# A change to a kernel

A Trainium2 kernel in raw Bass. Each change is traced through the code before it is run; then its result is given, and at the end why.

## The inputs

From the reference program:

~~~python
D_MODEL = 1024
BATCH = 1
SEQ = 256
DEPTH = 1
D_RNN = 1024
RNN_BLOCKS = 16
RNN_BLOCK = D_RNN // RNN_BLOCKS
CONV_W = 4
RGLRU_C = 8.0
N_HEADS = 8
HEAD_DIM = 64
V_DIM = 2 * HEAD_DIM
ATT_QK = N_HEADS * 2 * HEAD_DIM
ATT_V = N_HEADS * V_DIM
Q_BLOCK = 128
N_BRANCH = 2
D_IN = 2 * D_RNN + 2 * ATT_QK + ATT_V + N_BRANCH * D_MODEL
NUM_BUCKETS = 32
MAX_EXACT = NUM_BUCKETS // 2
MAX_DISTANCE = 128
N_EXPERTS = 32
TOP_K = 4
D_FF = D_MODEL
SWIGLU_LIMIT = 7.0
SWIGLU_ALPHA = 1.702
MOE_BLOCK = 128
EPS = 1e-6
NEG_INF = -1e30
kernel_name = 'hybrid_rglru_diffattn_moe_block'
_drawn_inputs = setup_inputs
def setup_inputs(seed: int = 0) -> dict:
    key = jax.random.key(seed)
    ks = jax.random.split(key, 32)
    L = DEPTH
    def nrm(k, shape, scale):
        return jax.random.normal(k, shape, jnp.float32) * scale
    a0 = jax.random.uniform(ks[9], (L, D_RNN), jnp.float32, 0.9, 0.999)
    return {
        'x': nrm(ks[0], (BATCH, SEQ, D_MODEL), 1.0),
        'norm_mix_g': 1.0 + nrm(ks[1], (L, D_MODEL), 0.05),
        'w_in': nrm(ks[2], (L, D_MODEL, D_IN), D_MODEL ** -0.5),
        'conv_w': nrm(ks[3], (L, CONV_W, D_RNN), CONV_W ** -0.5),
        'conv_b': nrm(ks[4], (L, D_RNN), 0.02),
        'w_rg_a': nrm(ks[5], (L, RNN_BLOCKS, RNN_BLOCK, RNN_BLOCK), RNN_BLOCK ** -0.5),
        'b_rg_a': nrm(ks[6], (L, RNN_BLOCKS, RNN_BLOCK), 0.02),
        'w_rg_x': nrm(ks[7], (L, RNN_BLOCKS, RNN_BLOCK, RNN_BLOCK), RNN_BLOCK ** -0.5),
        'b_rg_x': nrm(ks[8], (L, RNN_BLOCKS, RNN_BLOCK), 0.02),
        'lru_lambda': jnp.log(a0) - jnp.log1p(-a0),
        'diff_lambda_q1': nrm(ks[10], (L, HEAD_DIM), 0.1),
        'diff_lambda_k1': nrm(ks[11], (L, HEAD_DIM), 0.1),
        'diff_lambda_q2': nrm(ks[12], (L, HEAD_DIM), 0.1),
        'diff_lambda_k2': nrm(ks[13], (L, HEAD_DIM), 0.1),
        'subln_g': 1.0 + nrm(ks[14], (L, V_DIM), 0.05),
        'rel_bias_table': nrm(ks[15], (NUM_BUCKETS, N_HEADS), 0.3),
        'w_proj_rnn': nrm(ks[16], (L, D_RNN, D_MODEL), D_RNN ** -0.5),
        'w_proj_att': nrm(ks[17], (L, ATT_V, D_MODEL), ATT_V ** -0.5),
        'w_out': nrm(ks[18], (L, D_MODEL, D_MODEL), D_MODEL ** -0.5),
        'norm_ffn_g': 1.0 + nrm(ks[19], (L, D_MODEL), 0.05),
        'w_router': nrm(ks[20], (L, D_MODEL, N_EXPERTS), D_MODEL ** -0.5),
        'b_router': nrm(ks[21], (L, N_EXPERTS), 0.01),
        'w_gate_e': nrm(ks[22], (L, N_EXPERTS, D_MODEL, D_FF), D_MODEL ** -0.5),
        'b_gate_e': nrm(ks[23], (L, N_EXPERTS, D_FF), 0.02),
        'w_up_e': nrm(ks[24], (L, N_EXPERTS, D_MODEL, D_FF), D_MODEL ** -0.5),
        'b_up_e': nrm(ks[25], (L, N_EXPERTS, D_FF), 0.02),
        'w_down_e': nrm(ks[26], (L, N_EXPERTS, D_FF, D_MODEL), D_FF ** -0.5),
        'b_down_e': nrm(ks[27], (L, N_EXPERTS, D_MODEL), 0.02),
        'norm_final_g': 1.0 + nrm(ks[28], (D_MODEL,), 0.05),
    }
def setup_inputs(seed=0):
    import zlib
    import numpy as np
    out = dict(_drawn_inputs(seed))
    spreads = {}
    factors = {'b_rg_a': 20.541,
     'b_rg_x': 14.037,
     'diff_lambda_q1': 4.374,
     'b_gate_e': 6.717,
     'b_up_e': 8.0,
     'b_down_e': 6.354,
     'b_router': 2.73}
    for name, (base, spread) in spreads.items():
        noise = np.random.default_rng([zlib.crc32(name.encode()), seed]).standard_normal(out[name].shape)
        drawn = base * np.exp(spread * noise) if base else spread * noise
        out[name] = __import__('jax').numpy.asarray(drawn.astype(out[name].dtype))
    for name, factor in factors.items():
        out[name] = (out[name] * factor).astype(out[name].dtype)
    return out
~~~

## The kernel

This version passes the check below. Parts that the changes do not touch are left out, as marked.

~~~python
import math
from contextlib import ExitStack
import numpy as np
import concourse.bass as bass
from concourse import mybir
F32 = mybir.dt.float32
BF16 = mybir.dt.bfloat16
I32 = mybir.dt.int32
ALU = mybir.AluOpType
ACT = mybir.ActivationFunctionType
AX_X = mybir.AxisListType.X
P = 128
D = 1024
KC = D // P
T = 256
TT = T // P
# ... lines 17 to 19 left out
RB = 64
NBUCKET = 32
NE = 32
TOPK = 4
JB = 64
JOBS = 48
MORE = JOBS - NE
AHEAD = 5
BODY = 2
# ... lines 29 to 31 left out
CH = 512
HALF = CH // 2
NQ = 2
HEAD_ROWS = 32
# ... lines 36 to 48 left out
COLUMN = {"xr": 0, "gr": D, "q": 2 * D, "k": 3 * D, "v": 4 * D, "g0": 5 * D, "g1": 6 * D}
# ... lines 50 to 63 left out
PIECES = [(0, CH, CH), (0, 0, CH), (1, 0, CH), (1, CH, 3 * P), (1, CH + 3 * P, P)]
# ... lines 65 to 114 left out
def hybrid_block(nc, A, out):
    with ExitStack() as ctx:
# ... lines 117 to 124 left out
        arena = sb("arena", [P, 12, 2048])
# ... lines 126 to 168 left out
        r_mask, r_gate = rt(320, TT, NE), rt(384, TT, NE)
        r_max, r_nmx, r_ngt, r_need = rt(448, TT, 8), rt(464, TT), rt(466, TT), rt(468, TT)
        r_sum, r_inv = rt(470, TT), rt(472, TT)
        novf, novf3, ends, starts = (arena[0:3 * NE if n else NE, 11, 480 + n:481 + n] for n in range(4))
        extra, bodies = arena[0:1, 11, 484:485], arena[0:1, 11, 485:486]
        under = arena[0:1, 11, 486:486 + MORE // (2 * BODY)]
        owork, late_rows = arena[0:3 * NE, 11, 64:64 + MORE], arena[0:3 * NE, 11, 192:192 + 2 * MORE]
        table = arena[0:3 * NE, 11, 512:512 + T]
        ident = sb("ident", [P, P])
        ones = sb("ones", [P, T])
        iota_slot = sb("iota_slot", [P, 2 * JB])
        iota_job = sb("iota_job", [3 * NE, JOBS])
        ecol = sb("ecol", [NE, 1])
# ... lines 182 to 197 left out
        jobi = sb("jobi", [1, 64], I32)
        scv = sc[:, :, :].rearrange("p a n -> p (a n)")
        bpart = scv.bitcast(BF16).rearrange("p (m n) -> p m n", m=3)
        tri = wm[:, 0:P]
# ... lines 202 to 204 left out
        jcol = columns[:, 0:TT * JOBS].rearrange("p (t n) -> p t n", t=TT)
        gcol = columns[:, TT * JOBS:2 * TT * JOBS].rearrange("p (t n) -> p t n", t=TT)
        both_columns = columns[:, 0:2 * TT * JOBS].rearrange("p (g t n) -> p g t n", g=2, t=TT)
        ohj = sp[:, :, :].rearrange("p a n -> p (a n)")[:, 0:JOBS]
# ... lines 209 to 211 left out
        last = [ctx.enter_context(nc.psum_tensor(f"bank{i}", [P, 512], F32)) for i in (6, 7)]
        bank = edge + [two[:, n, :] for two in both for n in range(2)] + last
# ... lines 214 to 271 left out
        dve_order = sem("dve_order")
# ... lines 273 to 292 left out
        def _(eng):
            eng.dma_start(hn[:, 0, :], A["x"][0, 0:P, :]).then_inc(x_loaded[0], 16)
            eng.dma_start(gain[:, :], A["norm_mix_g"].rearrange("l (c p) -> (l c) p", p=P)).then_inc(s["gain_then_block_21_loaded"], 16)
            for b in (0, 2, 1, 3):
                rows, col = b // 2 * CH, COLUMN["xr"] + b % 2 * CH
# ... lines 298 to 330 left out
            for g, name in enumerate(["w_rg_a", "w_rg_x"]):
                for half in range(2):
                    src = A[name][0].rearrange("(n b) c d -> b c n d", b=2)[half]
                    rows = half ^ g
# ... lines 335 to 350 left out
            def expert_load(m, slot, q, expert):
                if m == "w_down_e":
                    rows = D // NQ
# ... lines 354 to 375 left out
            for b, place in ((1, query_12), (3, query_22)):
                rows, col = b // 2 * CH, COLUMN["q"] + CH
# ... lines 378 to 393 left out
            def block_load(j, b):
                m = BLOCKED[j]
                w = A[{"prnn": "w_proj_rnn", "patt": "w_proj_att"}[m] if j >= 4 else "w_in"][0]
                rows, col = b // 2 * CH, (COLUMN[m] if j < 4 else 0) + b % 2 * CH
# ... lines 398 to 413 left out
            for copy in range(3):
                rows = slice(copy * NE, (copy + 1) * NE)
# ... lines 416 to 521 left out
            def load_quarters(i, x, expert, used, early):
                for q in range(NQ):
# ... lines 524 to 526 left out
                    first, last = q * KQ + 2, KC - 1 if q else KQ
# ... lines 528 to 546 left out
            more = eng.value_load(jobi[0:1, JOBS + 1:JOBS + 2], min_val=5, max_val=9)
# ... lines 548 to 552 left out
            first = expert_of(more * (2 * BODY) + 2 * AHEAD)
# ... lines 554 to 558 left out
            for q in range(NQ):
                place_free(more, AHEAD, 4, q)
                rows = A["w_down_e"][0][first, q * CH:(q + 1) * CH, :].rearrange("a (p k) n -> p (a k) n", p=P)
# ... lines 562 to 565 left out
            for h in range(2):
                for q in range(NQ):
                    rows = A["w_down_e"][0][second, q * CH:(q + 1) * CH, h * CH:(h + 1) * CH].rearrange("a (p k) n -> p (a k) n", p=P)
# ... lines 569 to 583 left out
        def _(eng):
# ... lines 585 to 617 left out
        def _(eng):
# ... lines 619 to 636 left out
            eng.activation(xr_quarters[2], quarters(xr_bank[0]), ACT.Copy).then_inc(s["unit_out"], 1)
# ... lines 638 to 662 left out
            eng.activation(xr_quarters[0], quarters(xr_bank[2]), ACT.Copy).then_inc(s["unit_out"], 6)
# ... lines 664 to 666 left out
            eng.activation(part_one, bank[2][:, :], ACT.Copy).then_inc(s["unit_out"], 1)
            eng.wait_ge(s["unit_done"], unit("v", 3) + 1)
            eng.activation(part_five, bank[5][:, :], ACT.Copy).then_inc(s["unit_out"], 7)
# ... lines 670 to 681 left out
            eng.activation(query_quarters[2], quarters(query_bank[0]), ACT.Copy, scale=HD ** -0.5).then_inc(s["unit_out"], 1)
# ... lines 683 to 695 left out
            eng.activation(query_quarters[0], quarters(query_bank[2]), ACT.Copy, scale=HD ** -0.5).then_inc(s["unit_out"], 6)
# ... lines 697 to 706 left out
            def weights_out(h):
# ... lines 708 to 710 left out
                eng.activation(wT[:, :], bank[6][:, 0:384], ACT.Copy).then_inc(s["weights_out"], 1)
# ... lines 712 to 742 left out
            eng.activation(bpart, brow_tops, ACT.Copy).then_inc(s["bias_row_terms"], 1)
# ... lines 744 to 763 left out
            for copy in range(3):
                rows = slice(copy * NE, (copy + 1) * NE)
# ... lines 766 to 768 left out
            eng.activation(out_part, out_bank[0][:, :], ACT.Copy, scale=0.5).then_inc(s["unit_out"], 1)
            eng.wait_ge(s["merged"], 4)
            for n, (t, lo, wide) in enumerate(PIECES):
# ... lines 772 to 774 left out
                if n in (0, 2):
                    eng.wait_ge(s["ffn_turned"], n + 1)
                    eng.activation(xT[:, lo // P:(lo + wide) // P, t * P:(t + 1) * P], quarters(turned_bank[n]), ACT.Copy
# ... lines 778 to 780 left out
                eng.activation(by_step(x2p[:, t, :])[:, :, lo // KC:(lo + wide) // KC],
                               columns_of(part), ACT.Copy).then_inc(s["residual_copied"], 1)
            eng.activation(st[:, 0, 0:1], ones[:, 0:1], ACT.Exp)
            for t in range(TT):
# ... lines 785 to 795 stand in the diff
                    eng.wait_ge(job["gate_ready"], n)
                    eng.activation(sg, gm, ACT.Sigmoid, scale=SWIGLU_ALPHA).then_inc(job["sigmoid"], 1)
                def activation_out(b):
                    eng.wait_ge(job["activation_turned"], it * (2 * BODY) + (2 * i + b + 2))
                    eng.activation(avT[b], quarters(bank[0 if b else 3]), ACT.Copy).then_inc(job["activation_out"], 1)
                def output_out(b):
                    ps = bank[1 if b else 3]
                    eng.wait_ge(job["down_done"], it * (2 * BODY) + (2 * i + b + 1))
                    eng.activation(ys[1 - b][JB:P], ps[JB:P, :], ACT.Copy
                                   ).then_inc(job["output_half_out"], 1)
                    eng.activation(ys[b][0:JB], ps[0:JB, :], ACT.Copy
                                   ).then_inc(job["output_out"], 1)
                sigmoid(0)
                activation_out(0)
                sigmoid(1)
                eng.wait_ge(job["scatter_turned"], it * BODY + (i + 2))
# ... lines 812 to 823 stand in the diff
            one_pair(turns, 1, False)
            def last_output(h):
                eng.wait_ge(job["down_done"], turns * (2 * BODY) + (4 + h))
                eng.activation(ys[0][JB:P, h * HALF:(h + 1) * HALF], bank[3 if h else 1][JB:P, 0:HALF], ACT.Copy
                               ).then_inc(job["output_out"], 1)
            def final_square(t, h, n):
                eng.wait_ge(job["scattered"], turns * (4 * BODY) + (6 + 4 * h + 2 * t))
# ... lines 831 to 849 left out
        def _(eng):
            count = [0]
            def link(ins):
                count[0] += 1
                ins.then_inc(dve_order, 1)
                eng.wait_ge(dve_order, count[0])
# ... lines 856 to 874 left out
            first, second = hT[:, :, 0:P], hT[:, :, P:T]
# ... lines 876 to 882 left out
            eng.tensor_tensor(xr_12[:, 0:2], xr_12[:, 0:2], xr_11[:, 0:2], ALU.subtract).then_inc(s["sums_ready"], 1)
            eng.wait_ge(s["low_half_then_late_tables_loaded"], 16)
            eng.tensor_tensor(xr_12[:, 2:KQ], xr_12[:, 2:KQ], xr_11[:, 2:KQ], ALU.subtract).then_inc(s["sums_ready"], 1)
            eng.wait_ge(s["token_then_query_sums_ready"], 1)
            eng.tensor_tensor(token_sums[1], token_sums[0], first[:, 0:KQ], ALU.subtract).then_inc(s["token_then_query_sums_ready"], 1)
# ... lines 888 to 892 left out
            eng.tensor_tensor(token_sums[2], first[:, 0:KQ], second[:, 0:KQ], ALU.subtract).then_inc(s["token_then_query_sums_ready"], 1)
            eng.wait_ge(s["unit_done"], xr_done(0))
            eng.wait_ge(s["sums_ready"], 4)
            eng.tensor_tensor(xr_11, xr_two, xr_11, ALU.subtract).then_inc(s["sums_ready"], 1)
            eng.tensor_tensor(token_sums[3], first[:, KQ:KC], token_sums[1], ALU.subtract).then_inc(s["token_then_query_sums_ready"], 1)
            eng.wait_ge(s["unit_done"], xr_done(2))
            eng.tensor_tensor(xr_21, xr_21, xr_two, ALU.subtract).then_inc(s["sums_ready"], 1)
            _, xr_q12, xr_q21, xr_q22 = xr_quarters
# ... lines 901 to 922 left out
            eng.tensor_tensor(weight_sums[0], high[:, 0:KQ], low[:, 0:KQ], ALU.subtract).then_inc(s["sums_ready"], 1)
            xr_part(6, xr_q12, xr_q12, 4)
            for n in range(4):
                if n == 1:
                    xr_part(5, xr_q21, xr_q21, 5)
                if n == 2:
                    eng.wait_ge(s["sums_ready"], SUMS_OF_XR + 1)
                    eng.tensor_tensor(weight_sums[1], high[:, KQ:KC], weight_sums[0], ALU.subtract).then_inc(s["sums_ready"], 1)
                    eng.wait_ge(s["unit_out"], 7)
                if n == 3:
                    eng.wait_ge(s["unit_done"], xr_done(6))
                    eng.wait_ge(s["sums_ready"], SUMS_OF_XR + 2)
                    eng.tensor_tensor(weight_sums[3], low[:, KQ:KC], weight_sums[1], ALU.subtract).then_inc(s["sums_ready"], 1)
# ... lines 936 to 948 left out
            eng.tensor_tensor(weight_sums[2], high[:, KQ:KC], high[:, 0:KQ], ALU.subtract).then_inc(s["sums_ready"], 1)
# ... lines 950 to 968 left out
            eng.tensor_tensor(query_one, query_12, query_11, ALU.subtract).then_inc(s["token_then_query_sums_ready"], 1)
# ... lines 970 to 985 left out
            for n in range(2):
                link(eng.tensor_tensor(lamv[:, 2 * n, :], lamv[:, 2 * n, :], lamv[:, 2 * n + 1, :], ALU.mult))
                eng.reduce_sum(lam[:, n:n + 1], lamv[:, 2 * n, :], AX_X).then_inc(s["lambda_sums_ready"], 1)
# ... lines 989 to 991 left out
            eng.tensor_tensor(query_two, query_22, query_one, ALU.subtract).then_inc(s["token_then_query_sums_ready"], 1)
# ... lines 993 to 996 left out
            _, query_q12, query_q21, query_q22 = query_quarters
# ... lines 998 to 1006 left out
            def block_sum(j, n):
                b11, b12, b21, b22 = blocks_at[j]
                one, two, three, four = sums_at[j]
                if n == 0:
                    eng.wait_ge(block_loaded[0], 16 * (j + 2))
                    eng.wait_ge(block_loaded[1], 16 * (j + 2))
                    ins = eng.tensor_tensor(one, b12, b11, ALU.subtract)
                if n == 1:
                    eng.wait_ge(block_loaded[3], 16 * (j + 2))
                    if j > 0:
                        eng.wait_ge(s["unit_done"], block_done(j - 1, 4 if j == 5 else 2))
                    else:
                        eng.wait_ge(s["unit_done"], q_done(4))
                    eng.wait_ge(s["sums_ready"], block_sums(j, 1))
                    ins = eng.tensor_tensor(two, b22, one, ALU.subtract)
                if n == 2:
                    if j > 0:
                        eng.wait_ge(s["unit_done"], block_done(j - 1, (0, 1, 1, 1, 6, 3)[j]))
                    else:
                        eng.wait_ge(s["parts_ready"], PARTS_OF_VALUE)
                    eng.wait_ge(s["sums_ready"], block_sums(j, 2))
                    ins = eng.tensor_tensor(three, two, b11, ALU.subtract)
                if n == 3:
                    eng.wait_ge(block_loaded[2], 16 * (j + 2))
                    if j > 0:
                        eng.wait_ge(s["unit_done"], block_done(j - 1, 3))
                    else:
                        eng.wait_ge(s["unit_done"], q_done(5))
                    if j == 4:
                        eng.wait_ge(s["unit_done"], block_done(3, 6))
                    if j == 5:
                        eng.wait_ge(s["unit_done"], block_done(4, 5))
                    ins = eng.tensor_tensor(four, b21, two, ALU.subtract)
                ins.then_inc(s["sums_ready"], 1)
            def block_part(j, n):
                if n == 0 or n == 2 and j < 4:
                    return
                _, q12, q21, q22 = block_quarters[j]
                done = {1: 0, 2: 1, 3: 1, 4: 2, 5: 3, 6: 4}[n]
                eng.wait_ge(s["unit_done"], block_done(j, n))
                if n == 1:
                    eng.wait_ge(s["unit_out"], block_out(j, 1))
                    if j > 0:
                        eng.wait_ge(s["scan_ready"], 1)
                    if j == 5:
                        eng.wait_ge(s["prnn_gated"], 4)
                else:
                    eng.wait_ge(s["parts_ready"], block_parts(j, done))
                ps = quarters(block_bank(j, n))
                if n == 2:
                    gated(j, 0, ps)
                    return
                out, part = {1: (q12, q21), 3: (q22, q12), 4: (q22, q22), 5: (q21, q12), 6: (q12, q12)}[n]
                eng.tensor_tensor(out, part, ps, ALU.add).then_inc(s["parts_ready"], 1)
                if j >= 4 and n > 3:
                    eng.wait_ge(s["parts_ready"], block_parts(j, n - 1))
                    quarter = {4: 3, 5: 2, 6: 1}[n]
                    gated(j, quarter, block_quarters[j][quarter])
# ... lines 1065 to 1074 left out
            def token_sum(j, n):
                ready, base = (s["rnn_ready"], 1) if j == 4 else (s["att_ready"], 4)
                first, second = block_tokens[j][:, :, 0:P], block_tokens[j][:, :, P:T]
# ... lines 1078 to 1148 left out
            def bias_rest(n):
                m, rows = n // 2, slice(0, (2 - n % 2) * NE)
# ... lines 1151 to 1185 left out
            block_part(4, 1)
            block_sum(4, 3)
            eng.wait_ge(s["unit_out"], block_out(2, 2))
            eng.wait_ge(s["tanh_ready"], 2)
            block_part(4, 2)
# ... lines 1191 to 1193 left out
            eng.wait_ge(s["heads_std"], 1)
            eng.reciprocal(orr, orr).then_inc(s["heads_scaled"], 1)
# ... lines 1196 to 1212 stand in the diff
            token_sum(5, 3)
            eng.wait_ge(s["unit_out"], block_out(3, 2))
# ... lines 1215 to 1219 left out
            block_part(5, 1)
            block_part(5, 2)
# ... lines 1222 to 1243 left out
            def expert_onehot(b, n):
                eng.tensor_scalar(ohb[b], ones[:, 0:JB], ohj[:, n], None, ALU.mult).then_inc(job["expert_onehot"], 1)
# ... lines 1246 to 1280 left out
            def slots_in(t):
                eng.tensor_tensor(jcol[:, t, 0:NE], slot_place[t], r_mask[:, t, :], ALU.mult
                                  ).then_inc(s["slot_columns_ready"], 1)
# ... lines 1284 to 1340 left out
            input_in(0, low_banks[1], job["input_low"], 2, 2)
            eng.wait_ge(job["gathered_high"], 1)
# ... lines 1343 to 1357 stand in the diff
                link(eng.tensor_reduce(r_sum[:, t:t + 1], r_exp[:, t, :], AX_X, ALU.add))
                link(eng.reciprocal(r_inv[:, t:t + 1], r_sum[:, t:t + 1]))
# ... lines 1360 to 1393 stand in the diff
                def gate_in(b):
                    eng.wait_ge(job["gate_done"], n + (b + 1))
                    eng.tensor_scalar(gm, bank[0][:, :], LIMIT, None, ALU.min).then_inc(job["gate_clamped"], 1)
                    eng.wait_ge(job["gate_clamped"], n + (b + 1))
                    eng.wait_ge(job["sigmoid"], n + (b + 1))
                    eng.tensor_tensor(gm, gm, sg, ALU.mult).then_inc(job["gate_ready"], 1)
                def up_in(b):
                    eng.wait_ge(job["up_done"], n + (b + 1))
                    eng.tensor_scalar(uc, bank[1][:, :], LIMIT, -LIMIT, ALU.min, ALU.max).then_inc(job["up_clamped"], 1)
                    eng.wait_ge(job["gate_ready"], n + (b + 2))
                    eng.wait_ge(job["up_clamped"], n + (b + 1))
                    eng.wait_ge(job["activation_turned"], n + (b + 1))
                    eng.scalar_tensor_tensor(out=av, in0=uc, scalar=1.0, in1=gm, op0=ALU.add, op1=ALU.mult
                                             ).then_inc(job["activation"], 1)
                gate_in(0)
                up_in(0)
                expert_onehot(1, column(1))
                eng.wait_ge(job["scatter_turned"], it * BODY + (i + 1))
                first = iota_slot[:, :].rearrange("p (a b) -> p a b", a=2)
                for t in range(TT):
                    blocks = selw[:, t, :].rearrange("p (a b) -> p a b", a=3)
                    eng.tensor_scalar(blocks[:, 0:3:2, :], first, jcol[:, t, column(0)], gcol[:, t, column(0)],
                                      ALU.is_equal, ALU.mult)
                    ins = eng.tensor_scalar(blocks[:, 1, :], iota_slot[:, 0:JB], jcol[:, t, column(1)],
                                            gcol[:, t, column(1)], ALU.is_equal, ALU.mult)
                ins.then_inc(job["weighted_selection"], 1)
                if another:
                    eng.wait_ge(job["gathered_high"], it * BODY + (i + 1))
                    for t in range(TT):
                        ins = select(t, [column(2), column(3)])
# ... lines 1424 to 1437 stand in the diff
            one_pair(turns, 1, False)
            def last_output(h):
                eng.wait_ge(job["down_done"], turns * (2 * BODY) + (4 + h))
                eng.tensor_copy(ys[1][0:JB, h * HALF:(h + 1) * HALF], bank[3 if h else 1][0:JB, 0:HALF]
# ... lines 1442 to 1458 left out
        def _(eng):
# ... lines 1460 to 1466 left out
            eng.transpose(bank[7][:, 0:KC], gain[:, :], ident[0:KC, 0:KC]).then_inc(s["rows_turned"], 1)
# ... lines 1468 to 1513 left out
            eng.transpose(bank[7][:, 0:NV], pv[:, :], ident[0:NV, 0:NV]).then_inc(s["rows_turned"], 1)
# ... lines 1515 to 1524 left out
            first, second, low, high = hT[:, :, 0:P], hT[:, :, P:T], value_low, value_high
# ... lines 1526 to 1545 left out
            for n in range(KC // 2):
# ... lines 1547 to 1551 left out
                for b in range(2):
                    c = 2 * CONV_ORDER[n] + b
                    for g, turned in enumerate((xcT, xcS)):
                        for half in range(2):
                            rows = slice((half ^ g) * RB, (half ^ g) * RB + RB)
# ... lines 1557 to 1593 left out
            def block_product(j, n):
                u = unit(BLOCKED[j], n)
                ps = block_bank(j, n)
                b11, _, b21, b22 = blocks_at[j]
# ... lines 1598 to 1651 left out
            def turn_weights(h):
# ... lines 1653 to 1657 left out
                eng.transpose(bank[6][:, 2 * P:3 * P], wm[:, P:2 * P], ident[:, :]).then_inc(s["weights_turned"], 1)
# ... lines 1659 to 1688 left out
            for n in range(4):
                rows = slice(n * HEAD_ROWS, (n + 1) * HEAD_ROWS)
# ... lines 1691 to 1706 left out
            def out_last(h, between={}):
                _, lo, wide = PIECES[3 + h]
# ... lines 1709 to 1739 left out
            def slots_first():
                eng.wait_ge(s["triangle_ready"], 2)
                eng.wait_ge(s["mask_ready"], 1)
                eng.matmul(slot_place[0], tri, r_mask[:, 0, :], start=True, stop=True).then_inc(s["slots_done"], 1)
# ... lines 1744 to 1758 left out
            def keep_busy():
                for _ in range(2):
                    eng.matmul(bank[1][:, :], ones[:, 0:JB].bitcast(BF16), ones[:, :].bitcast(BF16), start=True, stop=True)
# ... lines 1762 to 1788 left out
            eng.wait_ge(s["residual_copied"], 2)
            gather_two(0, 0)
# ... lines 1791 to 1797 stand in the diff
            eng.wait_ge(job["selection"], 1)
            eng.wait_ge(s["residual_copied"], len(PIECES))
            gather_two(0, 1).then_inc(s["first_gathered"], 1)
            gather_two(1, 1).then_inc(job["gathered_low"], 1)
            def quarter_used(last):
# ... lines 1803 to 1812 stand in the diff
                    b = h ^ swap
                    ins = eng.matmul(ps[b * JB:(b + 1) * JB, :], lhsT, w[:, h * CH:(h + 1) * CH], **flags)
                return ins
            def block_of(turned, k):
                return turned[:, k % 4, (k // 4) * JB:(k // 4 + 1) * JB]
            def contraction(it, i, x, b, ps, q, between={}):
                w = ring[pair_slot(i, x)]
                if (i, x, q) == (0, 3, 1):
                    eng.wait_ge(s["fourth_then_early_quarter_loaded"], 32)
                if (i, x) == (0, 7):
                    eng.wait_ge(quarter_loaded[1][q], 16)
                eng.wait_ge(half_loaded[pair_slot(i, x)][q], pair_turn(it, i, x))
                if (i, x) in ((0, 6), (0, 7), (1, 3)):
                    eng.wait_ge(s["steps_ahead_loaded"], 16 * 7)
                for k in range(q * KQ, (q + 1) * KQ):
                    for work in between.get(k, ()):
                        work(ins)
                    step = w[:, k, :]
                    if i == 0 and x in step_apart and step_apart[x][0] == k:
                        eng.wait_ge(s["last_steps_loaded" if k else "first_steps_loaded"], 32)
                        step = step_apart[x][1]
                    ins = pair(ps, xgT[:, k, b * JB:(b + 1) * JB], step, start=(k == 0), stop=False)
                ins.then_inc(job["half_used"], 1)
            def down(it, i, x, b, ps, q):
# ... lines 1837 to 1840 left out
                eng.wait_ge(half_loaded[pair_slot(i, x)][q], pair_turn(it, i, x))
# ... lines 1842 to 1846 left out
            def turn_activation(ps):
                for c in range(4):
                    ins = eng.transpose(ps[:, c * P:(c + 1) * P], every_fourth(av, c), ident[:, :])
# ... lines 1850 to 1888 stand in the diff
                w = ring[pair_slot(1, 4)]
                for k in steps:
                    if k % KQ == 0:
                        eng.wait_ge(last_down_loaded[0][k // KQ], 16)
                    if k % KQ == 2:
                        eng.wait_ge(half_loaded[pair_slot(1, 4)][k // KQ], pair_turn(turns, 1, 4))
                    for part in range(2):
                        eng.matmul(halves(bank[3])[part * JB:(part + 1) * JB], block_of(avT[0], k),
# ... lines 1897 to 1905 left out
            def last_half(h, steps):
                w = ring[pair_slot(1, 5)]
                for k in steps:
                    if k % 2 == 0:
                        eng.wait_ge(last_pieces[h][k // 2], (16 if k < KQ else 32) if h == 0 else
                                    32 if k < KQ else pair_turn(turns, 1, 5))
# ... lines 1912 to 1917 left out
            def scatter_last(h):
                for t in range(TT):
                    for part in range(2):
# ... lines 1921 to 1927 stand in the diff
                eng.wait_ge(job["gate_clamped"], jobs + 1)
                contraction(it, i, 2, 1, bank[0], 0)
                eng.wait_ge(job["activation"], jobs + 1)
                turn_activation(bank[3])
                if not another:
                    add_residual(0, 1)
                contraction(it, i, 2, 1, bank[0], 1)
# ... lines 1935 to 1938 left out
                contraction(it, i, 3, 1, bank[1], 0)
                eng.wait_ge(job["weighted_selection"], pairs + 1)
                eng.wait_ge(job["activation_out"], jobs + 1)
                for h in range(2):
                    for t in range(TT):
                        ins = eng.transpose(bank[3][:, (2 * h + t) * P:(2 * h + t + 1) * P],
                                            selw[:, t, h * JB:h * JB + P], ident[:, :])
                ins.then_inc(job["scatter_turned"], 1)
                if not another:
# ... lines 1948 to 1953 stand in the diff
                else:
# ... lines 1955 to 1957 left out
                if another:
                    eng.wait_ge(job["selection"], pairs + 2)
# ... lines 1960 to 1969 stand in the diff
                    last_first_bias()
                eng.wait_ge(job["activation_out"], jobs + 2)
                if not another:
# ... lines 1973 to 1985 left out
                for q in range(NQ):
                    down(it, i, 5, 1, bank[1], q)
                add_bias(1, 2, bank[1], "down_done", 1)
                if another:
                    eng.wait_ge(job["input_low"], pairs + 2)
                    for t in range(TT):
# ... lines 1992 to 1997 stand in the diff
                            eng.wait_ge(job["output_out"], jobs + 2)
                        eng.matmul(bank[4 + 2 * t + h][:, :], scat[:, h, t, :], ys[h], start=(i == 0),
                                   stop=True, skip_group_check=True).then_inc(job["scattered"], 1)
                if another:
                    for q in range(NQ):
                        eng.wait_ge(job["input_high" if q else "input_low"], pairs + 2)
                        contraction(it, i, 6, 0, bank[0], q)
                    eng.wait_ge(job["expert_onehot"], jobs + 3)
                    add_bias(0, 0, bank[0], "gate_done")
# ... lines 2007 to 2013 stand in the diff
            one_pair(turns, 1, False)
# ... lines 2015 to 2033 left out
~~~

## The check

Each version is built for the chip and then run in the instruction-level simulator with its race detector on. The run must end, and the outputs must be finite and agree with the reference within bounds. A version can fail by a data race, a semaphore race, a deadlock, NaN or inf, wrong values, a read of memory that it has not written, or a refusal by the build. The simulator fills memory that was never written with NaN and refuses most reads of bytes that still belong to an earlier tile.

## Change 1, to the kernel above

~~~diff
--- before.py
+++ after.py
@@ -785,11 +785,7 @@
                 exps_of_logits(t)
             eng.activation(st[:, 0, 1:2], ones[:, 0:1], ACT.Sigmoid)
             eng.activation(table[2 * NE:3 * NE], ones[2 * NE:3 * NE, 0:T], ACT.Copy)
-            eng.wait_ge(s["table_turned"], 1)
-            eng.activation(table[0:2 * NE], bank[3][0:2 * NE, 0:T], ACT.Copy).then_inc(s["table_out"], 1)
-            eng.wait_ge(s["job_table_ready"], 1)
-            turns = eng.value_load(jobi[0:1, JOBS:JOBS + 1], min_val=7, max_val=11)
-            def one_pair(it, i, another=True):
+            def one_pair(it, i, another=True, first=False):
                 def sigmoid(b):
                     n = it * (2 * BODY) + (2 * i + b + 1)
                     eng.wait_ge(job["gate_clamped"], n)
@@ -812,12 +808,17 @@
                 eng.activation(scat, bank[3][:, :].rearrange("p (h t n) -> p h t n", h=2, t=TT), ACT.Copy
                                ).then_inc(job["scatter_ready"], 1)
                 activation_out(1)
+                if first:
+                    eng.wait_ge(s["table_turned"], 1)
+                    eng.activation(table[0:2 * NE], bank[6][0:2 * NE, 0:T], ACT.Copy).then_inc(s["table_out"], 1)
                 output_out(0)
                 if another:
                     output_out(1)
                 else:
                     eng.activation(st[:, 0, 2:3], ones[:, 0:1], ACT.Sqrt)
-            one_pair(0, 0)
+            one_pair(0, 0, first=True)
+            eng.wait_ge(s["job_table_ready"], 1)
+            turns = eng.value_load(jobi[0:1, JOBS:JOBS + 1], min_val=7, max_val=11)
             with eng.Fori(0, turns) as it:
                 for i in range(1, BODY + 1):
                     one_pair(it, i)
@@ -1196,17 +1197,17 @@
             block_part(4, 3)
             block_sum(5, 0)
             block_part(4, 4)
-            block_sum(5, 1)
-            block_sum(5, 2)
             for n in range(4):
                 two = slice(2 * n, 2 * n + 2)
                 eng.wait_ge(s["heads_summed"], n + 5)
                 eng.scalar_tensor_tensor(out=yaT[:, two, :], in0=oT[:, two, :], scalar=lam[:, 6:7],
                                          in1=halves(bank[2 + n]), op0=ALU.mult, op1=ALU.mult
                                          ).then_inc(s["att_ready"], 1)
-            block_part(4, 5)
+            block_sum(5, 1)
             token_sum(5, 0)
             token_sum(5, 1)
+            block_sum(5, 2)
+            block_part(4, 5)
             block_sum(5, 3)
             token_sum(5, 2)
             block_part(4, 6)
@@ -1343,15 +1344,6 @@
             input_in(1, bank[3], job["input_high"])
             for t in range(TT):
                 slots_in(t)
-            eng.wait_ge(s["counts_done"], 1)
-            total = bank[1][0:NE, 0:1]
-            link(eng.tensor_scalar(novf, total, float(JB), None, ALU.is_gt))
-            for b in range(2, T // JB):
-                ins = eng.scalar_tensor_tensor(out=novf, in0=total, scalar=float(b * JB), in1=novf, op0=ALU.is_gt,
-                                               op1=ALU.add)
-                if b < T // JB - 1:
-                    link(ins)
-            ins.then_inc(s["overflow_ready"], 1)
             for t in range(TT):
                 eng.wait_ge(s["route_exps"], t + 1)
                 link(eng.tensor_tensor(r_exp[:, t, :], r_exp[:, t, :], r_mask[:, t, :], ALU.mult))
@@ -1360,34 +1352,44 @@
                 eng.tensor_scalar(gcol[:, t, 0:NE], r_exp[:, t, :], r_inv[:, t:t + 1], None, ALU.mult
                                   ).then_inc(s["weight_ready"], 1)
             link(eng.memset(late_rows, 0.0))
-            eng.wait_ge(s["ends_done"], 1)
-            eng.tensor_copy(extra, bank[2][0:1, 1:2])
-            eng.tensor_copy(novf3, bank[2][0:3 * NE, 2:3])
-            link(eng.tensor_copy(ends, bank[2][0:3 * NE, 0:1]))
-            link(eng.tensor_tensor(starts, ends, novf3, ALU.subtract))
-            more = iota_job[0:3 * NE, 0:MORE]
-            link(eng.tensor_scalar(owork, more, ends, None, ALU.is_lt))
-            link(eng.scalar_tensor_tensor(out=ohj[0:3 * NE, NE:JOBS], in0=more, scalar=starts, in1=owork, op0=ALU.is_ge,
-                                          op1=ALU.mult))
-            slot_rows, gate_rows, block_rows = (slice(n * NE, (n + 1) * NE) for n in range(3))
-            eng.tensor_copy(late_rows[slot_rows, 0:MORE], ohj[slot_rows, NE:JOBS])
-            eng.tensor_copy(late_rows[gate_rows, MORE:2 * MORE], ohj[gate_rows, NE:JOBS])
-            link(eng.tensor_scalar(owork[block_rows], more[block_rows], starts[block_rows], -float(JB), ALU.subtract, ALU.mult))
-            eng.scalar_tensor_tensor(out=late_rows[block_rows, 0:MORE], in0=owork[block_rows], scalar=-float(JB),
-                                     in1=ohj[block_rows, NE:JOBS], op0=ALU.add, op1=ALU.mult).then_inc(s["jobs_ready"], 1)
-            tens = iota_job[0:1, 0:MORE].rearrange("p (a b) -> p a b", b=2 * BODY)[:, :, 0]
-            link(eng.tensor_scalar(under, tens, extra, None, ALU.is_lt))
-            link(eng.tensor_reduce(bodies, under, AX_X, ALU.add))
-            for n in range(2):
-                eng.tensor_scalar(jobi[0:1, JOBS + n:JOBS + n + 1], bodies, float(((NE - 4) // (2 * BODY), NE // (2 * BODY) - AHEAD // 2 - 1)[n]), None, ALU.add)
-            eng.wait_ge(s["late_columns_done"], 1)
-            eng.tensor_copy(both_columns[:, :, :, NE:JOBS],
-                            bank[2][:, 0:2 * TT * MORE].rearrange("p (t g n) -> p g t n", t=TT, g=2))
-            eng.tensor_copy(jobi[0:1, 0:JOBS], bank[2][0:1, 256:256 + JOBS]).then_inc(s["job_table_ready"], 1)
+            def overflowing():
+                eng.wait_ge(s["counts_done"], 1)
+                total = bank[7][0:NE, 0:1]
+                link(eng.tensor_scalar(novf, total, float(JB), None, ALU.is_gt))
+                for b in range(2, T // JB):
+                    ins = eng.scalar_tensor_tensor(out=novf, in0=total, scalar=float(b * JB), in1=novf, op0=ALU.is_gt,
+                                                   op1=ALU.add)
+                    if b < T // JB - 1:
+                        link(ins)
+                ins.then_inc(s["overflow_ready"], 1)
+            def late_jobs():
+                eng.wait_ge(s["ends_done"], 1)
+                eng.tensor_copy(extra, bank[4][0:1, 1:2])
+                eng.tensor_copy(novf3, bank[4][0:3 * NE, 2:3])
+                link(eng.tensor_copy(ends, bank[4][0:3 * NE, 0:1]))
+                link(eng.tensor_tensor(starts, ends, novf3, ALU.subtract))
+                more = iota_job[0:3 * NE, 0:MORE]
+                link(eng.tensor_scalar(owork, more, ends, None, ALU.is_lt))
+                link(eng.scalar_tensor_tensor(out=ohj[0:3 * NE, NE:JOBS], in0=more, scalar=starts, in1=owork, op0=ALU.is_ge,
+                                              op1=ALU.mult))
+                tens = iota_job[0:1, 0:MORE].rearrange("p (a b) -> p a b", b=2 * BODY)[:, :, 0]
+                link(eng.tensor_scalar(under, tens, extra, None, ALU.is_lt))
+                link(eng.tensor_reduce(bodies, under, AX_X, ALU.add))
+                for n in range(2):
+                    eng.tensor_scalar(jobi[0:1, JOBS + n:JOBS + n + 1], bodies, float(((NE - 4) // (2 * BODY), NE // (2 * BODY) - AHEAD // 2 - 1)[n]), None, ALU.add)
+                slot_rows, gate_rows, block_rows = (slice(n * NE, (n + 1) * NE) for n in range(3))
+                eng.tensor_copy(late_rows[slot_rows, 0:MORE], ohj[slot_rows, NE:JOBS])
+                eng.tensor_copy(late_rows[gate_rows, MORE:2 * MORE], ohj[gate_rows, NE:JOBS])
+                link(eng.tensor_scalar(owork[block_rows], more[block_rows], starts[block_rows], -float(JB), ALU.subtract, ALU.mult))
+                eng.scalar_tensor_tensor(out=late_rows[block_rows, 0:MORE], in0=owork[block_rows], scalar=-float(JB),
+                                         in1=ohj[block_rows, NE:JOBS], op0=ALU.add, op1=ALU.mult).then_inc(s["jobs_ready"], 1)
+            def late_jobs_in():
+                eng.wait_ge(s["late_columns_done"], 1)
+                eng.tensor_copy(both_columns[:, :, :, NE:JOBS],
+                                bank[5][:, 0:2 * TT * MORE].rearrange("p (t g n) -> p g t n", t=TT, g=2))
+                eng.tensor_copy(jobi[0:1, 0:JOBS], bank[5][0:1, 256:256 + JOBS]).then_inc(s["job_table_ready"], 1)
             eng.sem_inc(job["gate_ready"], 1)
-            eng.wait_ge(s["job_table_ready"], 1)
-            turns = eng.value_load(jobi[0:1, JOBS:JOBS + 1], min_val=7, max_val=11)
-            def one_pair(it, i, another=True):
+            def one_pair(it, i, another=True, first=False):
                 n = it * (2 * BODY) + 2 * i
                 def column(m):
                     return bass.ds(n + m, 1)
@@ -1424,14 +1426,22 @@
                     ins.then_inc(job["selection"], 1)
                 gate_in(1)
                 up_in(1)
+                if first:
+                    overflowing()
                 if another:
                     for q in range(NQ):
                         eng.wait_ge(job["gathered_high" if q else "gathered_low"], it * BODY + (i + 2))
                         input_in(q, bank[2], job["input_high" if q else "input_low"])
                         if q == 0:
+                            if first:
+                                late_jobs()
                             eng.wait_ge(job["down_done"], n + 1)
                             expert_onehot(0, column(2))
-            one_pair(0, 0)
+                            if first:
+                                late_jobs_in()
+            one_pair(0, 0, first=True)
+            eng.wait_ge(s["job_table_ready"], 1)
+            turns = eng.value_load(jobi[0:1, JOBS:JOBS + 1], min_val=7, max_val=11)
             with eng.Fori(0, turns) as it:
                 for i in range(1, BODY + 1):
                     one_pair(it, i)
@@ -1791,7 +1801,6 @@
             gather_two(1, 0)
             gather(1, bank[3], 0)
             eng.matmul(slot_place[1], ones[:, 0:P], r_mask[:, 0, :], start=True, stop=False)
-            keep_busy()
             eng.wait_ge(s["mask_ready"], 2)
             eng.matmul(slot_place[1], tri, r_mask[:, 1, :], start=False, stop=True).then_inc(s["slots_done"], 1)
             keep_busy()
@@ -1803,10 +1812,10 @@
                 last.then_inc(s["first_quarters_used"], 1)
             def gather_rest(_):
                 gather(1, bank[3], 1).then_inc(job["gathered_high"], 1)
-            def counts(_):
                 eng.wait_ge(job["input_low"], 1)
+            def counts():
                 for t in range(TT):
-                    ins = eng.matmul(bank[1][0:NE, 0:1], r_mask[:, t, :], ones[:, 0:1], start=(t == 0), stop=(t == TT - 1))
+                    ins = eng.matmul(bank[7][0:NE, 0:1], r_mask[:, t, :], ones[:, 0:1], start=(t == 0), stop=(t == TT - 1))
                 ins.then_inc(s["counts_done"], 1)
             def pair(ps, lhsT, w, swap=0, **flags):
                 for h in range(2):
@@ -1850,39 +1859,35 @@
                 ins.then_inc(job["activation_turned"], 1)
             def late_columns():
                 for t in range(TT):
-                    eng.matmul(bank[2][:, 2 * t * MORE:2 * (t + 1) * MORE], table[:, t * P:(t + 1) * P], late_rows,
+                    eng.matmul(bank[5][:, 2 * t * MORE:2 * (t + 1) * MORE], table[:, t * P:(t + 1) * P], late_rows,
                                start=True, stop=True)
-                eng.matmul(bank[2][0:1, 256:256 + JOBS], ecol[:, :], ohj[0:NE, :], start=True, stop=True
+                eng.matmul(bank[5][0:1, 256:256 + JOBS], ecol[:, :], ohj[0:NE, :], start=True, stop=True
                            ).then_inc(s["late_columns_done"], 1)
             eng.sem_inc(job["activation_turned"], 1)
             eng.sem_inc(job["scatter_turned"], 1)
             eng.wait_ge(s["first_input"], 1)
-            contraction(0, 0, 0, 0, bank[0], 0, {2: (quarter_used, gather_rest, counts)})
+            contraction(0, 0, 0, 0, bank[0], 0, {2: (quarter_used, gather_rest)})
             eng.wait_ge(job["input_high"], 1)
             contraction(0, 0, 0, 0, bank[0], 1, {6: (quarter_used,)})
             eng.wait_ge(s["bias_row_terms"], 7)
             eng.wait_ge(job["expert_onehot"], 1)
             add_bias(0, 0, bank[0], "gate_done")
-            eng.wait_ge(s["overflow_ready"], 1)
-            for copy in range(3):
-                rows = slice(copy * NE, (copy + 1) * NE)
-                eng.matmul(bank[2][rows, 0:1], tri[0:NE, 0:NE], novf, start=True, stop=True)
-                eng.matmul(bank[2][rows, 2:3], ident[0:NE, 0:NE], novf, start=True, stop=True)
-            eng.matmul(bank[2][0:1, 1:2], ones[0:NE, 0:1], novf, start=True, stop=True).then_inc(s["ends_done"], 1)
-            eng.wait_ge(s["slot_columns_ready"], TT)
-            eng.wait_ge(s["weight_ready"], TT)
-            for t in range(TT):
-                eng.transpose(bank[3][0:NE, t * P:(t + 1) * P], jcol[:, t, 0:NE], ident[:, :])
-                ins = eng.matmul(bank[3][NE:2 * NE, t * P:(t + 1) * P], gcol[:, t, 0:NE], ident[:, :], start=True, stop=True)
-            ins.then_inc(s["table_turned"], 1)
+            def ends_and_table():
+                eng.wait_ge(s["overflow_ready"], 1)
+                for copy in range(3):
+                    rows = slice(copy * NE, (copy + 1) * NE)
+                    eng.matmul(bank[4][rows, 0:1], tri[0:NE, 0:NE], novf, start=True, stop=True)
+                    eng.matmul(bank[4][rows, 2:3], ident[0:NE, 0:NE], novf, start=True, stop=True)
+                eng.matmul(bank[4][0:1, 1:2], ones[0:NE, 0:1], novf, start=True, stop=True).then_inc(s["ends_done"], 1)
+                eng.wait_ge(s["slot_columns_ready"], TT)
+                eng.wait_ge(s["weight_ready"], TT)
+                for t in range(TT):
+                    eng.transpose(bank[6][0:NE, t * P:(t + 1) * P], jcol[:, t, 0:NE], ident[:, :])
+                    ins = eng.matmul(bank[6][NE:2 * NE, t * P:(t + 1) * P], gcol[:, t, 0:NE], ident[:, :], start=True, stop=True)
+                ins.then_inc(s["table_turned"], 1)
             contraction(0, 0, 1, 0, bank[1], 0, {2: (quarter_used,)})
-            eng.wait_ge(s["table_out"], 1)
-            eng.wait_ge(s["jobs_ready"], 1)
-            late_columns()
             contraction(0, 0, 1, 0, bank[1], 1, {6: (quarter_used,)})
             add_bias(0, 1, bank[1], "up_done")
-            eng.wait_ge(s["job_table_ready"], 1)
-            turns = eng.value_load(jobi[0:1, JOBS:JOBS + 1], min_val=7, max_val=11)
             def part_columns(w, part):
                 return w.rearrange("p (h a n) -> p a h n", h=2, a=2)[:, part]
             def last_first(steps):
@@ -1921,7 +1926,7 @@
                         eng.matmul(bank[4 + 2 * t + h][:, part * HALF:(part + 1) * HALF], scat[:, part, t, :],
                                    ys[part][:, h * HALF:(h + 1) * HALF], start=False, stop=True, skip_group_check=True
                                    ).then_inc(job["scattered"], 1)
-            def one_pair(it, i, another=True):
+            def one_pair(it, i, another=True, first=False):
                 jobs, pairs = it * (2 * BODY) + 2 * i, it * BODY + i
                 if not another:
                     add_residual(0, 0)
@@ -1948,6 +1953,8 @@
                     add_residual(1, 1)
                 contraction(it, i, 3, 1, bank[1], 1)
                 add_bias(1, 1, bank[1], "up_done")
+                if first:
+                    counts()
                 eng.wait_ge(job["scatter_ready"], pairs + 1)
                 if another:
                     down(it, i, 4, 0, bank[3], 0)
@@ -1960,10 +1967,16 @@
                     for t in range(TT):
                         ins = gather(0, bank[2], t)
                     ins.then_inc(job["gathered_low"], 1)
+                if first:
+                    ends_and_table()
                 if another:
                     down(it, i, 4, 0, bank[3], 1)
                 else:
                     last_first(range(KQ, KC))
+                if first:
+                    eng.wait_ge(s["table_out"], 1)
+                    eng.wait_ge(s["jobs_ready"], 1)
+                    late_columns()
                 if another:
                     add_bias(0, 2, bank[3], "down_done")
                 else:
@@ -1992,6 +2005,8 @@
                         ins = gather(1, bank[2], t)
                     ins.then_inc(job["gathered_high"], 1)
                 eng.wait_ge(job["output_half_out"], jobs + 2)
+                if first:
+                    eng.wait_ge(s["job_table_ready"], 1)
                 for t in range(TT):
                     for h in range(2):
                         if (t, h) == (0, 1):
@@ -2007,7 +2022,9 @@
                     for q in range(NQ):
                         contraction(it, i, 7, 0, bank[1], q)
                     add_bias(0, 1, bank[1], "up_done")
-            one_pair(0, 0)
+            one_pair(0, 0, first=True)
+            eng.wait_ge(s["job_table_ready"], 1)
+            turns = eng.value_load(jobi[0:1, JOBS:JOBS + 1], min_val=7, max_val=11)
             with eng.Fori(0, turns) as it:
                 for i in range(1, BODY + 1):
                     one_pair(it, i)
~~~

### Trace

1. Hunks in order.
- ACT: the `table_out` copy moves from before the pairs into `one_pair(..., first)`, after `activation_out(1)`, and reads bank[6] instead of bank[3]. The `turns` load moves after the first pair.
- DVE blocks: `block_sum(5,1)`, `block_sum(5,2)` and `block_part(4,5)` move later.
- DVE routing: the overflow count (now bank[7]), the late-job arithmetic (now bank[4]) and the copy-in (now bank[5]) become `overflowing`, `late_jobs` and `late_jobs_in`.
- DVE `one_pair` gets `first=False`, with three `if first:` calls. `turns` is loaded later.
- PE: one `keep_busy` goes. The `input_low` wait moves to the end of `gather_rest`. `counts` goes to bank[7], ends to bank[4], the turned table to bank[6], late columns to bank[5].
- PE `one_pair` gets `first` and calls `counts`, `ends_and_table` and `late_columns`, then waits on `job_table_ready` before the scatter.

2. DVE block order. `block_sum(5,1)` waits for `block_done(4, 4)`, which `block_part(4, 4)` above it already waited for. `block_sum(5,2)` waits for `block_done(4, 3)` and the sum before it. The `sums_ready` increments keep their order 5.0, 5.1, 5.2, 5.3. `att_ready` still gets its four products before `token_sum`. `block_part(4,5)` still precedes `block_sum(5,3)`, which needs product 5 of block 4. The PE side of these units is left out, so only the DVE order closes here.

3. Does the moved `input_low` wait leave bank[1] unprotected? `gather_rest` is still called at k = 2 of the first contraction, so the wait is still met before `contraction(0, 0, 1, 0, bank[1], 0, ...)`. That use of bank[1] is covered.

4. Can the first pair deadlock? PE: `add_bias(1, 1, ...)`, then `counts`. DVE: `up_in(1)` needs `up_done` 2, then `overflowing` needs `counts_done` 1. PE then gathers, waits for `overflow_ready`, and issues ends and table. DVE passes `gathered_low` 2, then `late_jobs` waits for `ends_done`. ACT copies the table after `table_turned`. PE meets `table_out` and `jobs_ready`, issues `late_columns`, and only then `add_bias(0, 2, ...)`, which gives `down_done` 1. DVE waits for that after `late_jobs`, then `late_jobs_in` gives `job_table_ready`. PE waits for it before the scatter. The printed chain has no cycle.

5. Banks in the first pair. Bank[7] is read by DVE before `overflow_ready`, bank[6] by ACT before `table_out`, banks 4 and 5 by DVE before `job_table_ready`. PE waits for all three before `eng.matmul(bank[4 + 2 * t + h]..., start=(i == 0)`. The Trainium skill's PSUM page says that a start clears the written bits of the whole bank over the quadrants written, so the small leftovers are overwritten. The first pair's use of the scatter banks is ordered.

6. Is the flag still a flag where DVE tests it? In DVE's `one_pair(it, i, another=True, first=False)` an unchanged line reads `first = iota_slot[:, :].rearrange("p (a b) -> p a b", a=2)`. It stands before the selection loop, hence before `gate_in(1)`, `up_in(1)` and `if first:`. It binds the same local name as the parameter. At all three tests `first` is therefore an access pattern, not True or False. An ordinary Python object tests true. No printed line shows how this class answers a truth test, but an answer of false would skip even the first pair's calls and leave PE waiting for `overflow_ready`. ACT and PE have no such rebinding in their printed `one_pair` lines.

7. With the object true, the calls are emitted in pair 0, in both pairs of the `Fori` body, and `overflowing` in `one_pair(turns, 1, False)` too. PE emits `counts`, ends and late columns only in pair 0. The waits `counts_done` 1, `ends_done` 1 and `late_columns_done` 1 are already satisfied in the loop and hold nothing.

8. Loop trip it = 0, i = 1. Does `overflowing` race on bank[7]? DVE has waited for `up_done`, which PE issued after pair 0's scatter. PE's pair 1 scatter comes after `eng.wait_ge(job["input_low"], pairs + 2)`, and DVE gives that increment in `input_in(0, ...)`, after `overflowing`. So this read of bank[7] is ordered, though it holds scatter sums rather than counts.

9. Same trip, `late_jobs`. It comes after that `input_low` increment and reads `bank[4][0:1, 1:2]`, `bank[4][0:3 * NE, 2:3]` and `bank[4][0:3 * NE, 0:1]`. PE, released by `input_low` 3, gathers bank[2], waits for `output_half_out` and `output_out` (both ACT increments, behind PE's own down products), and writes bank[4] with `scat`. The `job_table_ready` wait is under PE's true flag and is absent here. The later `expert_onehot` wait follows the scatter. No printed wait puts the DVE reads before PE's write to bank[4]. The PSUM page asks for a semaphore guard by bank and quadrant, and here there is none. The same holds for `late_jobs_in`: it reads `bank[5]` after `down_done`, while PE's scatter writes bank[5] with no wait on that read.

10. Further damage. Every trip rewrites `jobi`, `both_columns`, `novf` and `late_rows`, while other queues use `jobi`. Whether expert loads fill arena row 11 by then is left out. `link` in the loop waits on a fixed count, so from trip 1 its wait is already satisfied and no longer orders DVE's dependent operations. The vector page states that the DRAIN after each op does not make a read after a write on that engine safe. Extra increments of `job_table_ready` also come, but its waiters ask only for 1.

11. Forecast. The first pair looks sound. The rebinding of `first` replays the job-table code in every later pair, and the first certain unordered access in printed code is DVE's read of bank[4] against PE's scatter in the first loop trip. A race report is expected there. A semaphore complaint over `dve_order` in the loop, a refusal by the builder, or wrong values are the alternatives.

Verdict before the run: it fails with a data race (chance of passing: 4 in 100).

### Result

The version failed with a data race.

~~~text
RaceCondition: Single-core race (core 0)
WRITE(arena) without proper synchronization with prior op READ(arena) which is DVE instruction #435, but this WRITE is only synchronized with DVE instructions through #424.
Prior Instruction I-2257 : DVE TensorScalarPtr wait:S[dve_order]>=151 out=[dt.float32@arena_set+23014:[[24576, 1], [1, 4]]] in=[dt.float32@iota_job_set:[[48, 1], [4, 4]], dt.float32@arena_set+23012:[[24576, 1], [1, 1]]] op0=AluOpType.is_lt reverse0=False op1=AluOpType.bypass reverse1=False apply_transpose=False is_tensor_scalar_addr=False is_scalar_tensor_tensor=False is_tensor_tensor_scan=False negate_second_output=False  update:S[dve_order]++1
Current Instruction I-1124 : ACT Activation out=[dt.float32@arena_set+22528:[[24576, 64], [1, 512]]] in=[dt.float32@banks2_set+512:[[1024, 64], [1, 512]], 0, 1, 0] func=ActivationFunctionType.Copy  update:S[job_output_out]++1
~~~

## Trying a fix

Step 6 names it: the local `first` shadows the flag. Offset 23012 is `extra`, so DVE #435 is the `under` comparison of a replayed `late_jobs`. In later pairs ACT's `job_output_out` write to arena row 11 waits for no `jobs_ready`. The flag must survive.

~~~diff
--- before.py
+++ after.py
@@ -1412,8 +1412,8 @@
                 expert_onehot(1, column(1))
                 eng.wait_ge(job["scatter_turned"], it * BODY + (i + 1))
-                first = iota_slot[:, :].rearrange("p (a b) -> p a b", a=2)
+                slot_pair = iota_slot[:, :].rearrange("p (a b) -> p a b", a=2)
                 for t in range(TT):
                     blocks = selw[:, t, :].rearrange("p (a b) -> p a b", a=3)
-                    eng.tensor_scalar(blocks[:, 0:3:2, :], first, jcol[:, t, column(0)], gcol[:, t, column(0)],
+                    eng.tensor_scalar(blocks[:, 0:3:2, :], slot_pair, jcol[:, t, column(0)], gcol[:, t, column(0)],
                                       ALU.is_equal, ALU.mult)
                     ins = eng.tensor_scalar(blocks[:, 1, :], iota_slot[:, 0:JB], jcol[:, t, column(1)],
~~~

With the flag intact, the three calls are emitted only in pair 0, where `jobs_ready` precedes PE's late columns and `down_done`, and so ACT's write to row 11. The banks are read before `job_table_ready` and the scatter. The rename adds no instruction or space. The remaining risk is a hidden fault of the move itself, in a left-out load or arena user; that weighs little. Chance of passing: 88 in 100.

The patched version passed the check.

The run confirms that the shadowed flag was the fault, though it was not run on a chip. The patch cures it: the job-table calls are emitted in pair 0 alone, with no added wait and no part of the change given up. Every printed use of the renamed view lies in the one hunk, and the printed `one_pair` lines of ACT and PE do not assign to `first`. Some lines of PE's `one_pair` are left out; for them the passing check is the evidence. The forecast's doubt about left-out lines did not come true in this check.

## Why change 1 failed

An assignment to a parameter's name rebinds it for the rest of the function: a Python rule, seen in the `first = iota_slot...` line ahead of the three tests. A wait that only pair 0 issues covers pair 0's run of the work it waits for, not the runs of that work that later pairs repeat.

Before the change DVE's `one_pair` had no such parameter, and the job-table code stood ahead of all pairs, so the rebinding harmed nothing.

On a chip (not run) harm follows: the overview calls unsynchronised concurrent access a real hazard, and the replay also rewrites `jobi` and `both_columns` from scatter banks.

The trace in hindsight. The forecast was right. Step 6 decided it, and step 7 drew the replay. Step 11 is false in "A race report is expected there", meaning at bank[4]: the check stopped at the arena, at DVE's read of `extra` against ACT's `ys` copy, and the place of `ys` stands in left-out lines. Step 9 is false in "waits for `output_half_out` and `output_out`" before writing `bank[4]`: the `output_out` wait stands under `(t, h) == (0, 1)`, after the `bank[4]` product at (0, 0). Its missing order against `late_jobs` still stands on the printed lines of the failing version; no run reported it, and the replayed read is absent from the patched version. Step 10 asked about expert loads in row 11; the writer there was ACT. Step 6's doubt over the truth test is likely settled, since pair 0 alone is ordered. Steps 2 and 10 touched left-out lines.

To carry over. When a parameter is added to an existing function, look through its body for an assignment to the same name ahead of the test. If one engine's copy rebinds it, check which one-time waits on the other engines no longer match the repeated work.
